# A change to a kernel

A Trainium2 kernel in Tile. Each change is traced through the code before it is run; then its result is given, and at the end why.

## The inputs

From the reference program:

~~~python
D_MODEL = 4096
BATCH = 1
SEQ = 256
DEPTH = 1
MIX_WIDTH = D_MODEL
ML_HEADS = 8
ML_DV = MIX_WIDTH // 2 // ML_HEADS
ML_DQK = ML_DV // 2
ML_WIDTH = ML_HEADS * ML_DV
ML_QK_WIDTH = ML_HEADS * ML_DQK
ML_CHUNK = 64
ML_CONV = 4
NSA_HEADS = 16
NSA_HD = (MIX_WIDTH - ML_WIDTH) // NSA_HEADS
NSA_GROUPS = 4
NSA_HPG = NSA_HEADS // NSA_GROUPS
NSA_WIDTH = NSA_HEADS * NSA_HD
NSA_KV_WIDTH = NSA_GROUPS * NSA_HD
CMP_STRIDE = 16
CMP_LEN = 2 * CMP_STRIDE
CMP_HIDDEN = 2 * NSA_HD
SEL_LEN = 64
SEL_TOPK = 16
SEL_QBLOCK = 64
WIN = 512
WIN_QBLOCK = 128
N_BRANCH = 3
REL_BUCKETS = 32
REL_MAX_DIST = 128
PLE_DIM = 256
EPS = 1e-6
NEG_INF = -1e30
FORCE_SCORE = 1e4
IN_SPLITS = (ML_QK_WIDTH, ML_QK_WIDTH, ML_WIDTH, ML_WIDTH, ML_WIDTH, ML_HEADS, ML_HEADS,
             NSA_WIDTH, NSA_KV_WIDTH, NSA_KV_WIDTH, NSA_KV_WIDTH, NSA_KV_WIDTH,
             NSA_KV_WIDTH, NSA_KV_WIDTH, NSA_HEADS * N_BRANCH, NSA_WIDTH)
IN_WIDTH = sum(IN_SPLITS)
_drawn_inputs = setup_inputs
def setup_inputs(seed: int = 0) -> dict:
    key = jax.random.key(seed)
    ks = jax.random.split(key, 20)
    L = DEPTH
    def nrm(k, shape, s):
        return s * jax.random.normal(k, shape, jnp.float32)
    return {
        'x': nrm(ks[0], (BATCH, SEQ, D_MODEL), 1.0),
        'p': nrm(ks[1], (DEPTH, BATCH, SEQ, PLE_DIM), 1.0),
        'norm_w': 1.0 + nrm(ks[2], (L, D_MODEL), 0.05),
        'w_in': nrm(ks[3], (L, D_MODEL, IN_WIDTH), D_MODEL ** -0.5),
        'ml_conv_w': nrm(ks[4], (L, ML_CONV, 2 * ML_QK_WIDTH), ML_CONV ** -0.5),
        'ml_i_bias': nrm(ks[5], (L, ML_HEADS), 0.1),
        'ml_f_bias': 3.0 + nrm(ks[6], (L, ML_HEADS), 0.5),
        'ml_head_norm_w': 1.0 + nrm(ks[7], (L, ML_HEADS, ML_DV), 0.05),
        'nsa_q_norm_w': 1.0 + nrm(ks[8], (L, NSA_HD), 0.05),
        'nsa_k_norm_w': 1.0 + nrm(ks[9], (L, N_BRANCH, NSA_HD), 0.05),
        'cmp_pe_k': nrm(ks[10], (L, CMP_LEN, NSA_HD), 0.1),
        'cmp_pe_v': nrm(ks[11], (L, CMP_LEN, NSA_HD), 0.1),
        'cmp_k_w1': nrm(ks[12], (L, CMP_LEN * NSA_HD, CMP_HIDDEN), (CMP_LEN * NSA_HD) ** -0.5),
        'cmp_k_w2': nrm(ks[13], (L, CMP_HIDDEN, NSA_HD), CMP_HIDDEN ** -0.5),
        'cmp_v_w1': nrm(ks[14], (L, CMP_LEN * NSA_HD, CMP_HIDDEN), (CMP_LEN * NSA_HD) ** -0.5),
        'cmp_v_w2': nrm(ks[15], (L, CMP_HIDDEN, NSA_HD), CMP_HIDDEN ** -0.5),
        'rel_bias': nrm(ks[16], (REL_BUCKETS, NSA_HEADS), 0.5),
        'w_out': nrm(ks[17], (L, MIX_WIDTH, D_MODEL), MIX_WIDTH ** -0.5),
        'ple_proj': nrm(ks[18], (L, PLE_DIM, D_MODEL), PLE_DIM ** -0.5),
        'ple_gate': nrm(ks[19], (L, D_MODEL, D_MODEL), D_MODEL ** -0.5),
    }
def setup_inputs(seed=0):
    import zlib
    import numpy as np
    out = dict(_drawn_inputs(seed))
    spreads = {}
    factors = {'ml_i_bias': 64.0,
     'ml_head_norm_w': 5.669,
     'nsa_q_norm_w': 8.0,
     'nsa_k_norm_w': 8.0,
     'cmp_pe_k': 8.0,
     'cmp_pe_v': 5.381,
     'rel_bias': 6.063}
    for name, (base, spread) in spreads.items():
        noise = np.random.default_rng([zlib.crc32(name.encode()), seed]).standard_normal(out[name].shape)
        drawn = base * np.exp(spread * noise) if base else spread * noise
        out[name] = __import__('jax').numpy.asarray(drawn.astype(out[name].dtype))
    for name, factor in factors.items():
        out[name] = (out[name] * factor).astype(out[name].dtype)
    return out
~~~

## The kernel

This version passes the check below. Parts that the changes do not touch are left out, as marked.

~~~python
from collections import deque
from contextlib import ExitStack
import numpy as np
import concourse.bass as bass
import concourse.tile as tile
from concourse import mybir
from concourse._compat import with_exitstack
from concourse.masks import make_identity
F32 = mybir.dt.float32
F32R = mybir.dt.float32r
AF = mybir.ActivationFunctionType
OP = mybir.AluOpType
AX = mybir.AxisListType
S = 256
D = 4096
EPS = 1e-6
NEG = -1e30
NCMP = 15
HD = 128
COLS = {"kc": 10256, "vc": 10768, "ks": 11280, "vs": 11792, "kw": 12304, "vw": 12816}
COLS.update({f"nq{i}": 8208 + 512 * i for i in range(4)})
COLS.update({f"mq{i}": 512 * i for i in range(2)})
COLS.update({f"mk{i}": 1024 + 512 * i for i in range(2)})
COLS.update({f"mv{i}": 2048 + 512 * i for i in range(4)})
GATES = [("nz", 0), ("nz", 1), ("mz", 0), ("mo", 0), ("mz", 1), ("mo", 1)]
GATE0 = {"nz": 13376, "mz": 6144, "mo": 4096}
PAIRS = [("kc", "vc"), ("ks", "kw"), ("vs", "vw"), ("mv0", "mv1"), ("mv2", "mv3")]
SINGLES = ["nq0", "nq1", "nq2", "nq3", "mq0", "mk0", "mq1", "mk1"]
P1, P2, P3, P4, P5 = range(-11, -6)
LOOK = 3
RAWB = 6
MIXED = (3, 5, 7, 9, 11, 13)
MORE = 1
def _plan(head, mixed, between, tail):
    p = [("C", k) for k in head]
    for m, k in zip(mixed, between):
        ms = m if isinstance(m, tuple) else (m,)
        p += [("a", x) for x in ms] + [("C", k)] + [("c", x) for x in ms]
    return p + [("C", k) for k in tail]
PROJ = [("p", 0), ("p", 1)]
# ... lines 41 to 52 stand in the diff
    "x": {9: ("sq", None), 11: ("pt", None), 3: ("qt", None), 5: ("qt", None), 1: ("b", 0)},
    "y": {3: ("qt", None), 5: ("qt", None), 7: ("sq", None), 13: ("pt", None), 9: ("b", 0), 11: ("b", 1), 1: ("a", 0)},
}
HOMES["r"] = HOMES["y"]
PLANS[-1] = PLANS[3] = SHIFT
PLANS[0] = _plan((0, 1, 2, 3, 4, 5, 6, 7), (9, 11, 13), (8, 10, 12), (14, 15))
PLANS[4] = PLANS[0][:8] + PROJ + PLANS[0][8:]
PLANS.update({g: _plan((0,), (), (), ()) + PROJ + _plan((1,), MIXED, (2, 4, 6, 8, 10, 12), (14, 15)) for g in (5, 6, 7)})
class Acc:
    def __init__(self, n):
        self.n, self.i, self.t = n, 0, None
@with_exitstack
def hymba_block(ctx: ExitStack, tc: tile.TileContext, a, out: bass.AP):
    nc = tc.nc
    MM = nc.tensor.matmul
    cp = ctx.enter_context(tc.tile_pool(name="consts", bufs=1))
    sm_ = ctx.enter_context(tc.tile_pool(name="smalls", bufs=1))
    wk = ctx.enter_context(tc.tile_pool(name="work", bufs=1))
    psp = ctx.enter_context(tc.tile_pool(name="psum", bufs=1, space=bass.MemoryType.PSUM))
    drp = ctx.enter_context(tc.tile_pool(name="dram", bufs=1, space=bass.MemoryType.DRAM))
    ctx.enter_context(tc.manual_schedule())
    def bank(bset, i, shape):
        if bset:
            return side(i, shape)
        return psp.tile(shape, F32, tag=f"mm{i // 2}", name=f"mm{i // 2}", bufs=2)
    def side(i, shape):
        return psp.tile(shape, F32, tag=f"sd{i}", name=f"sd{i}")
    def utile(shape):
        return wk.tile(shape, F32, tag="u", name="u", bufs=3)
    def sqtile(shape):
        return wk.tile(shape, F32, tag="sq", name="sq")
    def stile(shape):
        return wk.tile(shape, F32, tag="s", name="s", bufs=3)
    def pttile(shape):
        return wk.tile(shape, F32, tag="pt", name="pt", bufs=2)
    def small(shape, tag, bufs=2):
        return sm_.tile(shape, F32, tag=tag, name=tag, bufs=bufs)
    def const(name, shape):
        t = cp.tile(shape, F32, name=name + "_c")
        nc.gpsimd.dma_start(t, a[name])
        return t
    sm_.tile([128, 16], F32, name="pad")
    nw = cp.tile([128, 32], F32, name="nw")
    nc.scalar.dma_start(nw, a["nw"])
    warm = utile([128, 512])
    nc.vector.memset(warm, 0.0)
    nc.scalar.activation(warm[:, 0:1], warm[:, 1:2], AF.Copy)
    wps = side(3, [128, 512])
    for _ in range(3):
        MM(wps, warm[:, 128:256], warm, start=True, stop=True)
    idn = cp.tile([128, 128], F32, name="idn")
# ... lines 104 to 122 left out
    rt = cp.tile([128, 2], F32, name="rt")
# ... lines 124 to 128 left out
    kct = cp.tile([128, 4, NCMP], F32, name="kct")
    vcmp = wk.tile([128, 4, 128], F32, tag="vcmp", name="vcmp")
    mrow = cp.tile([8, 256], F32, name="mrow")
    gt = cp.tile([128, 3, 8], F32, name="gt")
    em = cp.tile([128, 2, 8], F32, name="em")
    hss = cp.tile([128, 2, 8], F32, name="hss")
    rr = cp.tile([128, 2, 8], F32, name="rr")
    mrow_d = drp.tile([8, 256], F32, name="mrow_d")
    rext_d = drp.tile([16, 384], F32, name="rext_d")
    fifo, urgent, dry = deque(), deque(), []
    shut = [None]
    behind = deque()
    done = set()
    def step(queues=None):
        for queue in queues or (urgent, fifo):
            while queue:
                try:
                    next(queue[0])
                    return True
                except StopIteration:
                    queue.popleft()
        return False
    def step_dry():
        for g in list(dry):
            got = next(g, g)
            if got is g:
                dry.remove(g)
            elif got == "wait":
                continue
            return True
        return False
    def require(flag):
        n = 0
        while flag not in done:
            n += 1
            assert (step() or step_dry()) and n < 10000, flag
    def rsqrt(dst, src, n):
        nc.scalar.activation(dst, src, AF.Sqrt, scale=1.0 / n, bias=epst[0:dst.shape[0]])
        nc.vector.reciprocal(dst, dst)
    def scaled(dst, ps, t, eng):
        if eng:
            nc.scalar.activation(dst, ps, AF.Copy, scale=rt[:, t:t + 1])
        else:
            nc.vector.tensor_scalar(dst, ps, rt[:, t:t + 1], None, op0=OP.mult)
    nat = [None] * 4
    def t_rms():
        ssq = small([128, 2, 4], "ssq")
        def load(j):
            nat[j] = wk.tile([128, 2, 1024], F32, tag=f"nat{j % 2}", name=f"xn{j}")
            nc.sync.dma_start(nat[j], a["x"][:, j * 1024:(j + 1) * 1024].rearrange("(t p) c -> p t c", p=128))
        while "x15" not in done:
# ... lines 180 to 193 stand in the diff
        nc.vector.tensor_reduce(ss, ssq, axis=AX.X, op=OP.add)
        yield
        rsqrt(rt, ss, D)
        nc.vector.tensor_scalar(cw, knw, qnw[:, 0:1], HD ** -0.5, op0=OP.mult, op1=OP.mult)
        done.add("rt")
        yield
    def t_onehot():
        held["oh"] = wk.tile([33, 864], F32, tag="sq", name="oh")
        nc.gpsimd.dma_start(held["oh"], a["onehot"])
        yield
    def t_tables():
        oh = held.pop("oh")
        p0 = side(0, [16, 384])
        MM(p0, rel33, oh[:, 0:384], start=True, stop=True)
        p1 = side(1, [128, 15, 16])
        for c in range(15):
            i0 = 384 + 128 - 16 * c - 31 + 255
            MM(p1[:, c, :], oh[:, i0:i0 + 128], rel33, start=True, stop=True)
            if c % 5 == 4:
                yield
        rext = stile([16, 384])
        nc.vector.tensor_copy(rext, p0)
        nc.gpsimd.dma_start(rext_d, rext)
        nc.vector.tensor_copy(biasc[:, 0:15], p1)
        yield
    def evac_u(ps, flag):
        u = utile([128, 2, 512])
        scaled(u[:, 0], ps[0], 0, True)
        scaled(u[:, 1], ps[1], 1, False)
        done.add(flag)
        return u
    def transposed(u, t):
        p = side(t, [128, 4, 128])
        for i in range(4):
            nc.tensor.transpose(p[:, i, :], u[:, t, i * 128:(i + 1) * 128], idn)
        return p
    held = {}
    def t_c2(us):
        for kv in range(2):
            u = us[1 - kv]
            ct = wk.tile([128, 4, 256], F32, tag="qt", name="ct", bufs=2)
            held[f"c{kv}"] = ct
            pp = [transposed(u, 0), transposed(u, 1)]
            yield
            nc.scalar.activation(ct[:, :, 0:128], pp[0], AF.Copy)
            nc.vector.tensor_copy(ct[:, :, 128:256], pp[1])
            yield
        done.add("ct")
    xq = [None] * 4
    def t_xp():
        while "ct" not in done:
            yield "wait"
# ... lines 246 to 266 left out
    def t_small_a():
# ... lines 268 to 276 left out
        dry.append(t_onehot())
        yield
    def t_small_b():
# ... lines 280 to 315 left out
        nc.scalar.activation(em, p[:, 3:5, :], AF.Exp, scale=-1.0)
        yield
    def normed(u):
# ... lines 319 to 325 left out
        nc.scalar.activation(ss, ss, AF.Sqrt, scale=1.0 / HD, bias=epst)
# ... lines 327 to 330 left out
    def t_kk(us):
# ... lines 332 to 338 left out
        def root(br):
            nc.scalar.activation(ss[br], ss[br], AF.Sqrt, scale=1.0 / HD, bias=epst)
# ... lines 341 to 344 left out
        def keep(br, pp):
            kh, kl = held["kh"], held["kl"]
            c = cw[:, br + 1:br + 2]
            for t in range(2):
                r = slice(t * 128, (t + 1) * 128)
                nc.scalar.activation(kh[:, :, br, r], pp[t], AF.Copy, scale=c)
# ... lines 351 to 382 left out
    def t_cmp_b():
# ... lines 384 to 416 left out
        nc.scalar.activation(kn, pk, AF.Copy, scale=ss[0:60, 0:1])
# ... lines 418 to 424 left out
    def t_evac(ps, flag):
        held[flag] = evac_u(ps, flag)
        unread.append(flag)
        yield
    def t_nq(flag, g):
# ... lines 430 to 508 left out
        def bias_max(i):
            h, t = units[i]
            n = 128 * (t + 1)
            sb[i] = stile([128, 2, n])
            nc.vector.tensor_tensor(sb[i], psd[i], tb.pop(i)[:, n - 1::-1][:, None, :].to_broadcast([128, 2, n]), op=OP.add)
            mx[i] = small([128, 2], "mx2", 3)
            nc.vector.tensor_reduce(mx[i], sb[i], axis=AX.X, op=OP.max, negate=True)
        def expo(i):
            sums[i] = small([128, 2], "sm2", 3)
            for b in range(2):
                nc.scalar.activation(sb[i][:, b], sb[i][:, b], AF.Exp, bias=mx[i][:, b:b + 1],
                                     accum_out=sums[i][:, b:b + 1])
        def coef(i):
            h, t = units[i]
            nc.vector.reciprocal(sums[i], sums[i])
            nc.vector.tensor_mul(sums[i], sums[i], sg4[:, t, 4 * g + h, 1:3])
        def scale(i):
            for b in range(2):
                nc.scalar.activation(sb[i][:, b], sb[i][:, b], AF.Copy, scale=sums[i][:, b:b + 1])
        def trans(i):
            h, t = units[i]
            psd[i] = side(1, [128, 2, t + 1, 128])
            for b in range(2):
                for s in range(t + 1):
                    nc.tensor.transpose(psd[i][:, b, s, :], sb[i][:, b, s * 128:(s + 1) * 128], idn)
        def copy_pt(i):
            h, t = units[i]
            ptb[i] = pttile([128, 2, t + 1, 128])
            nc.vector.tensor_copy(ptb[i], psd[i])
        def pv(i):
            h, t = units[i]
            if h == 0:
                o[t] = side(2 + t, [128, 4, 128])
            for b in range(2):
                for s in range(t + 1):
                    MM(o[t][:, h, :], ptb[i][:, b, s, :], v[:, s, b, g * 128:(g + 1) * 128],
                       start=(h == 0 and b == 0 and s == 0), stop=False)
            if h == 3:
                MM(o[t].rearrange("p h d -> p (h d)"), cm["pct"][:, t, :], cm["bd"].rearrange("p h d -> p (h d)"),
                   start=False, stop=True)
        def out_t(t):
            nc.scalar.activation(y[:, t, (g % 2) * 512:(g % 2) * 512 + 512], o[t].rearrange("p h d -> p (h d)"), AF.Copy)
        def at(f, i):
            if 0 <= i < 8:
                f(i)
        branch = compressed()
        for i in range(11):
            at(scores, i)
            at(trans, i - 2)
            next(branch, None)
            at(pv, i - 3)
# ... lines 560 to 568 stand in the diff
                y = nat[2 + g // 2]
                out_t(0)
            if i == 10:
                out_t(1)
                done.add(f"nq{g}")
            yield
    def t_mqk(flag, k, j):
        u = held.pop(flag)
        pp = [transposed(u, 0), transposed(u, 1)]
        unread.remove(flag)
        c = utile([128, 4, 264])
        nc.gpsimd.memset(c[:, :, 0:3], 0.0)
        yield
        nc.scalar.activation(c[:, :, 3:131], pp[0], AF.Copy)
        nc.vector.tensor_copy(c[:, :, 131:259], pp[1])
        yield
        acc = sqtile([128, 4, 256])
        for h in range(4):
            w = cwt[:, 8 * k + 4 * j + h]
            nc.vector.tensor_scalar(acc[:, h], c[:, h, 0:256], w[:, 0:1], None, op0=OP.mult)
            for i in range(1, 4):
                nc.vector.scalar_tensor_tensor(acc[:, h], c[:, h, i:i + 256], w[:, i:i + 1], acc[:, h],
                                               op0=OP.mult, op1=OP.add)
            yield
        r = wk.tile([128, 4, 256], F32, tag="qt", name="mqk", bufs=2)
        nc.scalar.activation(r, acc, AF.Silu)
        held[f"m{k}"] = r
        yield
    def t_mlstm(j):
        q, k, v = held["m0"], held["m1"], held[f"mv{j}"]
        mbs = {}
        def load_m(hl):
            mbs[hl] = wk.tile([128, 2, 128], F32, tag="tb", name="mb", bufs=3)
            nc.gpsimd.dma_start(mbs[hl], bass.AP(tensor=mrow_d.tensor, offset=mrow_d.offset + (4 * j + hl) * 256,
                                                 ap=[[0, 128], [1, 256]]))
        for hl in range(2):
            load_m(hl)
        y = nat[j] = wk.tile([128, 2, 1024], F32, tag=f"nat{j}", name=f"y{j}")
        yield
        st = [{} for _ in range(4)]
        def scores(hl):
            ps = st[hl]["ps"] = side(hl % 2, [128, 3, 128])
            MM(ps[:, 0:2, :].rearrange("p a b -> p (a b)"), k[:, hl, 0:128], q[:, hl, :], start=True, stop=True)
            MM(ps[:, 2, :], k[:, hl, 128:256], q[:, hl, 128:256], start=True, stop=True)
        def decay(hl):
            h, mb = 4 * j + hl, mbs.pop(hl)
            if hl + 2 < 4:
                load_m(hl + 2)
            w = st[hl]["w"] = stile([128, 3, 128])
            tm = st[hl]["tm"] = stile([128, 2, 128])
            nc.vector.tensor_tensor(tm, mb, future[:, None, :].to_broadcast([128, 2, 128]), op=OP.add)
            nc.scalar.activation(w[:, 1], mb[:, 1], AF.Exp, bias=gt[:, 1, h:h + 1], scale=-1.0)
        def decay2(hl):
            h, w, tm = 4 * j + hl, st[hl]["w"], st[hl]["tm"]
            nc.scalar.activation(w[:, 0], tm[:, 0], AF.Exp, bias=gt[:, 0, h:h + 1], scale=-1.0)
            nc.scalar.activation(w[:, 2], tm[:, 1], AF.Exp, bias=gt[:, 2, h:h + 1], scale=-1.0)
# ... lines 625 to 633 left out
        def normal(hl):
# ... lines 635 to 643 left out
            for t in range(2):
                nc.scalar.activation(jk[:, t], n[t][:, 0:256], AF.Square, scale=dn[:, t:t + 1],
                                     accum_out=hss[:, t, h:h + 1])
                nc.scalar.activation(y[:, t, hl * 256:hl * 256 + 256], n[t][:, 0:256], AF.Copy, scale=dn[:, t:t + 1])
# ... lines 648 to 662 left out
    def mixed_tiles(kp, which):
        tag, i = HOMES[which][kp]
        if tag == "pt":
            return [wk.tile([128, 4, 128], F32R, tag="pt", name="cb", bufs=2) for _ in range(2)]
# ... lines 667 to 673 left out
    def t_mix(kps, flag, after=None, gap=0):
        f = {}
        while after and after not in done:
            yield "wait"
        for i in range(len(kps) + 1):
            if i:
                nc.vector.tensor_sub(cb[flag, kps[i - 1]][1], f[i - 1], cb[flag, kps[i - 1]][0])
                done.add(f"{flag}{kps[i - 1] // 2}m")
            if i == len(kps):
                return
            c, b = kps[i] // 2, 2 * (kps[i] % 2)
            v = f[i] = stile([128, 4, 128])
            nc.vector.tensor_add(v.rearrange("p a t -> p (a t)"), sh[c][:, b:b + 2].rearrange("p k t -> p (k t)"),
                                 sl[c][:, b:b + 2].rearrange("p k t -> p (k t)"))
            for _ in range(1 + gap):
                yield
            nc.vector.tensor_sub(v[:, 3:0:-2], v[:, 1::-1], v[:, 3:0:-2])
            nc.vector.tensor_sub(v[:, 0], v[:, 0], v[:, 3])
            nc.vector.tensor_sub(v[:, 2], v[:, 2], v[:, 0])
            for _ in range(1 + gap):
                yield
            cb[flag, kps[i]] = mixed_tiles(kps[i], flag)
            nc.scalar.activation(cb[flag, kps[i]][0], v, AF.Copy)
            yield
    def t_stat(chunks, weighted, bset=1, pace=2, pause=0):
        def chunk(c, col0, gate, flag):
# ... lines 700 to 709 left out
            for half in range(2):
                p, hs = pp[half], slice(2 * half, 2 * half + 2)
                w = [hnw[:, col0 // 128 + 2 * half + i:col0 // 128 + 2 * half + i + 1] for i in range(2)] if scales else None
                if 2 * c + half in MIXED and c >= 4:
                    f[half] = stile([128, 4, 128])
                    if scales:
                        for i in range(2):
                            nc.scalar.activation(f[half][:, 2 * i:2 * i + 2].rearrange("p a t -> p (a t)"), p[:, i],
                                                 AF.Copy, scale=w[i])
# ... lines 719 to 722 left out
                if scales:
                    for i in range(2):
                        nc.scalar.activation(sh[c][:, 2 * half + i], p[:, i], AF.Copy, scale=w[i])
# ... lines 726 to 757 left out
        while under_way or waiting:
            for _ in range(len(under_way)):
                g = under_way.popleft()
                if next(g, g) is not g:
                    under_way.append(g)
            if waiting and pause <= 0 and waiting[0][2] in done:
                g = chunk(*waiting.popleft())
                next(g)
                under_way.append(g)
# ... lines 767 to 770 left out
    def gemm_unit(src, mm, pre=None, post=None, kind="wide"):
        units.append(dict(src=src, mm=mm, pre=pre, post=post, kind=kind))
    ngroup = [0]
    evq = []
    def wide_group(name, w, stat_flag, post, marks=None, after=None):
# ... lines 776 to 778 left out
        evq.append(flag)
# ... lines 780 to 806 left out
    def add(*gens):
        fifo.extend(gens)
    xraw = {}
    def split_x(k):
# ... lines 811 to 814 left out
        nc.scalar.activation(sh[c][:, kk], x, AF.Copy, scale=nw[:, k:k + 1])
        nc.vector.scalar_tensor_tensor(sl[c][:, kk], x, nw[:, k:k + 1], sh[c][:, kk],
                                       op0=OP.mult, op1=OP.subtract)
    def evac(ps, flag):
        while len(unread) > 1:
            assert step()
        urgent.append(t_evac(ps, flag))
    def p1_post(name):
        kind, i = name[:2], int(name[2:])
        def post(ps, flag):
# ... lines 825 to 829 left out
            if name == "nq3":
                dry.append(t_mix((9, 11), "w", "nq3"))
                dry.append(t_mix((3, 5), "w", "nq3"))
            if name == "mk0":
                add(t_mlstm(0))
                dry.append(t_mix((13, 7), "w", "ml0"))
        return post
    def small_group():
# ... lines 838 to 840 left out
        evq.append(flag)
# ... lines 842 to 844 left out
        for u in range(4):
# ... lines 846 to 850 left out
            gemm_unit(a["w_small"][u], mm, pre if u == 0 else None,
                      (lambda: urgent.append(t_fold(box["ps"], flag))) if u == 3 else None, kind="narrow")
    cbox = {}
    def cmp_unit(u):
# ... lines 855 to 859 left out
        def mm(raw, _):
# ... lines 861 to 866 left out
        gemm_unit(a["w1"][u], mm, pre, (lambda: urgent.append(t_cmp_a(cbox["ps"]))) if u == 15 else None, kind="raw")
# ... lines 868 to 891 left out
        nc.vector.scalar_tensor_tensor(nd[:, 1, 512:1024], p7, -1.0, nd[:, 1, 512:1024], op0=OP.mult, op1=OP.add)
        done.add(f"oth{g}")
        yield
        nc.vector.tensor_add(nd[:, 1, 0:512], nd[:, 1, 0:512], v)
        nc.vector.tensor_add(nd[:, :, 512:1024], nd[:, :, 512:1024], x[:, None, :].to_broadcast([128, 2, 512]))
        done.add(f"mix{g}")
        yield
    def t_x1_own(g, own):
        while f"mix{g}" not in done:
            yield
        for j in range(2):
            for t in range(2):
                c = nat[g][:, t, 512 - 512 * j:1024 - 512 * j]
                nc.vector.tensor_add(c, own[t][j].t, c)
        done.add(f"own{g}")
        yield
    dst, same = {}, {}
    def t_in_oth(g, oth):
        p1, q5, q6, p7 = (o.t for o in oth)
        same[g] = (lambda x: x.rearrange("p (h d) -> p h d", d=256)) if g in (P4, P5) else (lambda x: x)
        f = same[g]
        if g in (P1, P2):
            us = held[f"u{g}"] = [utile([128, 2, 512]), utile([128, 2, 512])]
            d = dst[g] = lambda j, t: us[j][:, t]
        elif g == P3:
            kept = held["v"] = wk.tile([128, 2, 2, 512], F32, tag="b", name="vsw")
            d = dst[g] = lambda j, t: kept[:, t, 1 - j]
        else:
            n = g - P4
            mv = wk.tile([128, 2080], F32, tag="ab"[n], name="mv")
            kept = held[f"mv{n}"] = mv[:, 0:2056].rearrange("p (t h d) -> p t h d", t=2, h=4)
            nc.gpsimd.memset(kept[:, :, :, 256:257], 1.0)
            d = dst[g] = lambda j, t: kept[:, t, 2 - 2 * j:4 - 2 * j, 0:256]
        x, v = stile([128, 512]), stile([128, 512])
        nc.scalar.activation(x, q6, AF.Copy)
        nc.scalar.activation(d(1, 0), f(p1), AF.Copy)
        nc.vector.tensor_sub(v, p1, x)
        yield
        nc.vector.tensor_sub(d(0, 0), f(q5), f(v))
        nc.vector.tensor_add(d(1, 1), f(p7), f(v))
        yield
        nc.vector.scalar_tensor_tensor(d(0, 1), f(p7), -1.0, d(0, 0), op0=OP.mult, op1=OP.add)
        done.add(f"oth{g}")
        done.add(f"mix{g}")
        yield
    def t_in_own(g, own):
        while f"mix{g}" not in done:
            yield
        d, f = dst[g], same[g]
        for j in range(2):
            for t in range(2):
# ... lines 943 to 948 stand in the diff
            yield
        if g == P1:
            add(t_c2(held.pop(f"u{g}")), t_small_a())
            dry.extend([t_xp(), t_mix((1,), "u", "xq3")])
        elif g == P2:
            add(t_tables(), t_kk(held.pop(f"u{g}")))
        elif g == P4:
# ... lines 956 to 962 stand in the diff
        tmp = utile([128, 2, 512])
        x, v = us[0][:, 0], tmp[:, 1]
        nc.scalar.activation(tmp[:, 0], q6, AF.Copy)
        nc.scalar.activation(us[1][:, 0], p1, AF.Copy)
        nc.vector.tensor_sub(v, p1, tmp[:, 0])
        yield
        nc.vector.tensor_sub(x, q5, v)
        nc.vector.tensor_add(us[1][:, 1], p7, v)
        yield
        nc.vector.scalar_tensor_tensor(us[0][:, 1], p7, -1.0, x, op0=OP.mult, op1=OP.add)
        done.add(f"oth{g}")
        done.add(f"mix{g}")
        yield
    def t_out_own(g, own, us, pj):
        while f"mix{g}" not in done:
            yield
        x1 = nat[g - 4]
        if g == 7:
            parts = [(j, t, c) for j in range(2) for t in range(2)
                     for c in ((slice(0, 256), slice(256, 512)) if t and j else (slice(0, 512),))]
            for i in range(len(parts) + 1):
                if i < len(parts):
                    j, t, c = parts[i]
                    nc.vector.tensor_add(us[j][:, t, c], own[t][j].t[:, c], us[j][:, t, c])
                    nc.scalar.activation(us[j][:, t, c], us[j][:, t, c], AF.Sigmoid)
                if i:
                    j, t, c = parts[i - 1]
                    w, c0 = us[j][:, t, c], 512 - 512 * j + c.start
                    n = c.stop - c.start
                    nc.vector.tensor_tensor(w, w, pj[:, j, t, c], op=OP.mult)
                    nc.vector.tensor_add(w, w, x1[:, t, c0:c0 + n])
                    nc.sync.dma_start(out[t * 128:(t + 1) * 128, 3072 + c0:3072 + c0 + n], w)
            done.add("own7")
            return
        for j in range(2):
            for t in range(2):
                nc.vector.tensor_add(us[j][:, t], own[t][j].t, us[j][:, t])
        done.add(f"own{g}")
        yield
        for j in range(2):
            u = us[j]
            nc.scalar.activation(u, u, AF.Sigmoid)
            nc.vector.tensor_tensor(u, u, pj[:, j], op=OP.mult)
            yield
            c0 = 512 - 512 * j
            nc.vector.tensor_add(u, u, x1[:, :, c0:c0 + 512])
            nc.gpsimd.dma_start(out[:, (g - 4) * 1024 + c0:(g - 4) * 1024 + c0 + 512].rearrange("(t p) c -> p t c", p=128), u)
            yield
    def t_gate_own(g, own, us):
        while f"mix{g}" not in done:
            yield
        for j in range(2):
            for t in range(2):
                nc.vector.tensor_add(us[j][:, t], own[t][j].t, us[j][:, t])
        done.add(f"own{g}")
# ... lines 1018 to 1020 left out
        for j in range(2):
            u, c0 = us[j], 512 - 512 * j
            for t in range(2):
                nc.scalar.activation(u[:, t], u[:, t], AF.Sigmoid if kind == "mo" else AF.Silu, scale=rt[:, t:t + 1])
# ... lines 1025 to 1032 left out
                nc.vector.tensor_tensor(y[:, :, c0:c0 + 512], y[:, :, c0:c0 + 512], u, op=OP.mult)
            yield
    def emit(seq):
        for acc, s, m in seq:
            MM(acc.t, s, m, start=acc.i == 0, stop=acc.i == acc.n - 1)
            acc.i += 1
    def pair_group(g, w, stat):
        plan = PLANS[g]
        bset = g % 2 if g >= -6 else 0
        mixset = "u" if g < P5 else "w" if g == P5 else stat
        before = evq[-2:]
        evq.extend([f"own{g}"] * 2)
        nC, nM = (sum(1 for kind, _ in plan if kind == x) for x in "Ca")
        own = [[Acc(6 * nC + (0 if (t, j) == (1, 0) else 3 * nM)) for j in range(2)] for t in range(2)]
        oth = [Acc(3 * nM) for _ in range(4)]
        us, pj, raw, left, tail = [], {}, {}, {c: 2 for c in range(8)}, []
        def start():
            if g <= -6:
                for flag in before:
                    require(flag)
            else:
                require(f"oth{g - 1}")
            if g in (0, 4):
                require(f"{stat}1")
            for i, (t, j) in enumerate(((0, 0), (1, 0), (0, 1), (1, 1))):
                own[t][j].t = bank(bset, i, [128, 512])
        def start_oth():
            if g < -6:
                while fifo:
                    step([fifo])
                shut[0] = f"oth{g}"
            else:
                require(f"own{g - 1}" if g > -6 else "ml1")
            require(f"{stat}7")
            if g >= 4:
                require(f"pj{g}")
            for i in range(4):
                oth[i].t = bank(1 - bset, i, [128, 512])
        def blocks(kp):
            c, b = kp // 2, 2 * (kp % 2)
            return lambda k, t: (sh[c][:, b + k, t * 128:(t + 1) * 128], sl[c][:, b + k, t * 128:(t + 1) * 128])
        def product(acc, st, hi, lo):
            return [(acc, st[0], hi), (acc, st[1], hi), (acc, st[0], lo)]
        def both(*products):
            emit([p for ps in zip(*products) for p in ps])
        def mixed(kp, i):
            s = mixset if (mixset, kp) in cb else "w"
            return cb[s, kp][0][:, i], cb[s, kp][1][:, i]
        def new_activations(g, chunks, b):
            if g < 0:
                add(t_stat([(c, (c * 512 + 2048) % 4096, f"p1_{c}", f"y{c}") for c in chunks], range(16), b, pace=1 + b, pause=1 - b))
# ... lines 1084 to 1090 stand in the diff
                if not left[kp // 2]:
                    done.add(f"p{1 + (g == 3)}_{kp // 2}")
        first, first_a = [True], [True]
        def unit(src, split, mm, kp=None, opens=False, post=None):
            def pre():
                if first[0]:
                    start()
                    first[0] = False
                if kp is not None:
                    require(f"{mixset}{kp // 2}m" if opens else f"{stat}{kp // 2}")
                if opens and first_a[0]:
                    start_oth()
                    first_a[0] = False
            units.append(dict(src=src, mm=mm, pre=pre, post=post, kind="pair", split=split))
        def sums(kp, k):
            r0, r = raw[kp]
            if k == 0:
                nc.vector.tensor_add(r0[:, 1], r0[:, 1], r0[:, 0])
                nc.vector.tensor_add(r0[:, 0], r0[:, 0], r[:, 0])
            else:
                nc.vector.tensor_add(r[:, 0], r[:, 0], r0[:, 1])
                nc.vector.tensor_add(r[:, 1], r[:, 1], r[:, 0])
        opened = deque()
        def split_and_sum(r, kp=None):
            hl = split_all(r)
            if opened and opened[0][0] != kp:
                sums(*opened.popleft())
            return hl
        def c_unit(kp, k, last):
            split = split_and_sum
            def mm(hi, lo):
                bl = blocks(kp)
                if last:
                    tail.append((bl, k, hi, lo))
                    if len(tail) < (4 if g == 7 else 2):
                        return
                    if g < -6:
                        for j in range(2):
                            for bl, k_, hi, lo in tail:
                                both(*(product(own[t][j], bl(k_, t), hi[:, j], lo[:, j]) for t in range(2)))
                        return
                    order = [(t, j) for j in range(2) for t in range(2)]
                    seq = [(b, i) for b in order[0:2] for i in range(3)] + [(b, 3) for b in order[0:2]]
                    for (t, j), i in seq + [(b, i) for b in order[2:4] for i in range(4)]:
                        bl, k_, hi, lo = tail[i]
                        emit(product(own[t][j], bl(k_, t), hi[:, j], lo[:, j]))
                    return
                for j in range(2):
                    both(*(product(own[t][j], bl(k, t), hi[:, j], lo[:, j]) for t in range(2)))
            def post():
# ... lines 1141 to 1143 left out
        def a_units(kp):
# ... lines 1145 to 1147 left out
            def split2(r):
                raw[kp].append(r)
                opened.extend(((kp, 0), (kp, 1)))
# ... lines 1151 to 1153 left out
            def mm2(hi, lo):
                both(product(own[0][0], mixed(kp, 2), hi[:, 0], lo[:, 0]),
                     product(own[0][1], blocks(kp)(1, 0), hi[:, 1], lo[:, 1]))
            unit(w[kp, 0], split1, mm1, kp, True)
            unit(w[kp, 1], split2, mm2, kp, True)
        def c_units(kp, last):
# ... lines 1160 to 1162 left out
            def mm2(hi, lo):
                both(product(oth[2], mixed(kp, 0), hi[:, 0], lo[:, 0]),
                     product(own[1][1], blocks(kp)(1, 1), hi[:, 1], lo[:, 1]))
            def post():
                finish(kp)
                if last:
                    urgent.append(t_in_oth(g, oth) if g < -6 else t_x1_oth(g, oth) if 0 <= g < 4 else t_out_oth(g, oth, us))
                    if g in (-1, 3):
                        new_activations(g, range(2), 0)
            unit(None, lambda _: split_and_sum(raw[kp][0], kp), mm1)
            unit(None, lambda _: split_and_sum(raw[kp][1], kp), mm2, post=post)
        def p_unit(j):
            box = {}
            def pre():
                require("p")
                require(f"own{g - 1}")
# ... lines 1179 to 1197 left out
            units.append(dict(src=a["ple_proj"][2 * (g - 4) + 1 - j], mm=mm, pre=pre, post=lambda: urgent.append(t_pj()),
                              kind="pair", split=lambda r: split_all(r)))
        marks = max(i for i, (kind, _) in enumerate(plan) if kind == "c")
        for i, (kind, kp) in enumerate(plan):
            if kind == "C":
                for k in range(2):
                    if g == P3 and i < 4:
# ... lines 1205 to 1222 left out
        def end():
            if fin:
                fin()
            if g < -6:
                urgent.append(t_in_own(g, own))
                require(f"own{g}")
            elif g < 0:
                urgent.append(t_gate_own(g, own, us))
            elif g < 4:
                urgent.append(t_x1_own(g, own))
            else:
                urgent.append(t_out_own(g, own, us, pj[0]))
# ... lines 1235 to 1246 left out
    for g in (P1, P2, P3, P4):
        pair_group(g, a["w_ip"][g - P1], "x")
        if g == P1:
# ... lines 1250 to 1252 left out
    pair_group(P5, a["w_ip"][P5 - P1], "x")
# ... lines 1254 to 1268 left out
            for j in range(2):
                nc.sync.dma_start(raws[n][:, j], units[n]["src"][:, j])
        else:
            nc.sync.dma_start(raws[n], units[n]["src"])
    held_raw = [0]
    def split_tiles():
        return (wk.tile([128, 2, 512], F32R, tag="whi", name="whi", bufs=LOOK + 1),
                wk.tile([128, 2, 512], F32R, tag="wlo", name="wlo", bufs=LOOK + 1))
    def split_all(r, keep=False):
        hi, lo = split_tiles()
        nc.scalar.activation(hi, r, AF.Copy)
        nc.vector.tensor_sub(lo, r, hi)
        held_raw[0] -= not keep
        return hi, lo
    def split_one(r):
        hi, lo = split_tiles()
        nc.scalar.activation(hi[:, 0], r[:, 1], AF.Copy)
        nc.vector.tensor_sub(lo[:, 0], r[:, 1], hi[:, 0])
        return hi, lo
    def split(n):
        r = raws.pop(n, None)
        if n == 0:
            hi, lo = split_tiles()
            for j in range(2):
                split_x(j)
                nc.scalar.activation(hi[:, j], r[:, j], AF.Copy)
                nc.vector.tensor_sub(lo[:, j], r[:, j], hi[:, j])
            splits[n] = (hi, lo)
            held_raw[0] -= 1
            return
        if n < 16:
            split_x(2 * n)
            split_x(2 * n + 1)
            if n == 15:
                done.add("x15")
        if units[n]["kind"] == "raw":
            splits[n] = (r, None)
        elif units[n]["kind"] == "narrow":
            hl = wk.tile([128, 8, 128], F32R, tag="whi", name="whl", bufs=LOOK + 1)
            nc.scalar.activation(hl[:, :, 0:64], r, AF.Copy)
            nc.vector.tensor_sub(hl[:, :, 64:128], r, hl[:, :, 0:64])
            splits[n] = (hl, None)
            held_raw[0] -= 1
        elif units[n]["kind"] == "pair":
            splits[n] = units[n]["split"](r)
        else:
            splits[n] = split_all(r)
    N = len(units)
    loads = deque(n for n in range(N) if units[n]["src"] is not None)
    def load_some():
        while loads and held_raw[0] < RAWB:
# ... lines 1320 to 1326 stand in the diff
    for n in range(N):
        un = units[n]
        late = un.get("late")
        if n + LOOK < N and not late:
            split(n + LOOK)
        while behind:
            behind.popleft()()
        load_some()
        if un["pre"]:
            un["pre"]()
        un["mm"](*splits.pop(n))
        if un["kind"] == "raw":
            held_raw[0] -= 1
        if un["post"]:
            un["post"]()
        if late:
            split(n + LOOK)
        if n >= 3:
            step([urgent])
            if shut[0] is None or shut[0] in done:
                step([fifo])
            step_dry()
    while step() or step_dry():
        pass
def _bucket(dist):
    n = np.maximum(dist, 0)
    nf = np.maximum(n, 1).astype(np.float32)
    large = 16 + (np.log(nf / np.float32(16)) / np.float32(np.log(8.0)) * np.float32(16)).astype(np.int32)
    return np.where(n < 16, n, np.minimum(large, 31))
def _onehot():
    d = np.concatenate([np.arange(384) - 128, np.arange(480) - 255])
    o = np.zeros((33, d.size), np.float32)
    o[np.where(d < 0, 32, _bucket(d)), np.arange(d.size)] = 1.0
    return o
def _blocks(w, cols):
    k = w.shape[0]
    o = np.empty((len(cols), k // 256, 128, 2, 512), w.dtype)
    for g, c in enumerate(cols):
        b = w[:, c:c + 512]
        o[g] = b.reshape(k // 256, 2, 128, 512).transpose(0, 2, 1, 3)
    return o
def _pairs(w):
    return np.ascontiguousarray(w.reshape(16, 2, 128, -1, 2, 512)[:, :, :, :, ::-1].transpose(3, 0, 1, 2, 4, 5))
def _layout(i):
    x = i["x"][0]
    w_in = i["w_in"][0]
    wide = [512 * n for n in range(8)]
    c = np.ascontiguousarray
    t = np.arange(256)[:, None]
    valid = (t >= 16 * np.arange(NCMP)[None] + 31).astype(np.float32)
    ar = {
# ... lines 1378 to 1417 left out
~~~

## The check

Each version is built for the chip and then run in the instruction-level simulator with its race detector on. The run must end, and the outputs must be finite and agree with the reference within bounds. A version can fail by a data race, a semaphore race, a deadlock, NaN or inf, wrong values, a read of memory that it has not written, or a refusal by the build. The simulator fills memory that was never written with NaN and refuses most reads of bytes that still belong to an earlier tile. Tile gives a tile its slot at its first write; tiles of one tag take their slots in the order in which the code first writes them, while other ready work may be reordered; a deadlock over slots is found when the kernel is built.

## Change 1, to the kernel above

~~~diff
--- before.py
+++ after.py
@@ -41,12 +41,14 @@
 FULL = _plan((0,), (3, 5, 7, (9, 11), 13, 1), (2, 4, 6, 8, 10, 12), (14, 15))
 SHIFT = _plan((0,), MIXED, (1, 2, 4, 6, 8, 10), (12, 14, 15))
 PLANS = {g: FULL for g in (-5, -4, -3, -2, 1, 2)}
-PLANS[P1] = _plan(range(9), (9, 11, 13), (10, 12, 14), (15,))
-PLANS[P2] = _plan((0, 1, 2, 4), (9, 11, 13, 3, 5), (6, 8, 10, 12, 14), (7, 15))
-PLANS[P3] = _plan((0, 1, 2, 4, 6, 8), (9, 11, 13, (3, 5)), (7, 10, 12, 14), (15,))
+PLANS[P1] = _plan(range(9), (9, 11), (10, 12), (13, 14, 15))
+PLANS[P2] = _plan((0, 1, 2, 4), (9, 11, 13, 3), (6, 8, 10, 12), (5, 7, 14, 15))
+PLANS[P3] = _plan((0, 1, 2, 4, 6, 8), (9, 11, (13, 3), 5), (7, 10, 12, 14), (15,))
 PLANS[P4] = _plan((0,), (9, 11, 13, 3, (5, 7), 1), (2, 4, 6, 8, 10, 12), (14, 15))
 PLANS[P5] = _plan((0, 1, 2, 4), (3, 5, (9, 11), 7, 13), (6, 8, 10, 12, 14), (15,))
-PLANS[-6] = _plan((0, 1, 2, 3, 4, 5, 6, 8), ((7, 9), (13, 11)), (10, 12), (14, 15))
+PLANS[-6] = _plan((0, 1, 2, 3, 4, 5, 6, 8), (7, 9, 13), (10, 11, 12), (14, 15))
+PLANS[-5] = _plan((0,), (7, 9, 13, (11, 3), 5, 1), (2, 4, 6, 8, 10, 12), (14, 15))
+PLANS[1] = _plan((0,), (9, 11, 13, (3, 5), 7, 1), (2, 4, 6, 8, 10, 12), (14, 15))
 HOMES = {
     "u": {9: ("nat2", 0), 11: ("nat2", 1), 13: ("nat3", 0), 7: ("nat3", 1), 3: ("a", 0), 5: ("a", 1), 1: ("qt", None)},
     "w": {9: ("nat1", 0), 11: ("nat1", 1), 3: ("b", 0), 5: ("b", 1), 13: ("a", 0), 7: ("a", 1)},
@@ -180,14 +182,13 @@
             yield "wait"
         load(0)
         yield "wait"
-        yield "wait"
         load(1)
         for j in range(4):
-            for _ in range(3):
+            for _ in range(2):
                 yield "wait"
             for t in range(2):
                 nc.scalar.activation(nat[j][:, t], nat[j][:, t], AF.Square, accum_out=ssq[:, t, j:j + 1])
-                yield
+            yield
             if j < 2:
                 load(j + 2)
         ss = small([128, 2], "ss")
@@ -560,9 +561,8 @@
             at(bias_max, i)
             at(copy_pt, i - 2)
             at(expo, i)
-            at(coef, i)
             if i < 8:
-                behind.append(lambda i=i: scale(i))
+                behind.append(lambda i=i: (coef(i), scale(i)))
             if i == 6:
                 if g % 2 == 0:
                     nat[2 + g // 2] = wk.tile([128, 2, 1024], F32, tag=f"nat{2 + g // 2}", name=f"y{2 + g // 2}")
@@ -943,6 +943,7 @@
                 nc.vector.tensor_add(d(j, t), f(own[t][j].t), d(j, t))
         done.add(f"own{g}")
         yield
+        assert "rt" in done
         for j in range(2):
             for t in range(2):
                 nc.scalar.activation(d(j, t), d(j, t), AF.Copy, scale=rt[:, t:t + 1])
@@ -956,7 +957,7 @@
             add(t_cmp_b(), t_small_b())
         elif g == P5:
             add(t_mlstm(1))
-            dry.extend([t_mix((9,), "x"), t_mix((11,), "x", "ml1"), t_mix((3, 5, 1), "x", "ml1")])
+            dry.extend([t_mix((9,), "x"), t_mix((11, 3, 5, 1), "x", "ml1", gap=1)])
     def t_out_oth(g, oth, us):
         p1, q5, q6, p7 = (o.t for o in oth)
         us[:] = [utile([128, 2, 512]), utile([128, 2, 512])]
@@ -1084,7 +1085,7 @@
             else:
                 add(t_stat([(c, c * 512, f"p2_{c}", f"r{c}") for c in chunks], (), b, pace=1 + b, pause=1 - b))
             if b:
-                add(t_mix((3, 5, 7, MORE), "y") if g < 0 else t_mix((3, 5, 7), "r", gap=1))
+                add(t_mix((3, 5, 7, MORE), "y", gap=2) if g < 0 else t_mix((3, 5, 7), "r", gap=2))
         def finish(kp):
             if g in (-1, 3):
                 left[kp // 2] -= 1
@@ -1320,7 +1321,7 @@
             held_raw[0] += 1
             load(loads.popleft())
     load_some()
-    dry.extend([t_rms(), t_mix((9, 11, 13), "u", "x15"), t_mix((3, 5, 7), "u", "rt")])
+    dry.extend([t_rms(), t_mix((9, 11), "u", "x15"), t_mix((13, 3, 5, 7), "u", "own-11")])
     for n in range(LOOK):
         split(n)
         load_some()
~~~

### Trace

1. The hunks, in order.
 - Plans for P1, P2, P3 and -6 are rewritten, and -5 and 1 leave FULL. Touched: `own`/`oth` counts, `cb` tiles, kept raws.
 - `t_rms`: fewer "wait" yields, and one yield per pair of squares (tags nat0, nat1, `ssq`).
 - `t_nq`: `coef` moves into the `behind` lambda (`sums`, tag sm2).
 - `t_in_own`: a Python assert on "rt".
 - After P5: x mixes 11, 3, 5, 1 become one generator with gap=1 (tags s, pt, qt, b).
 - y and r mixes: gap=2 (tag s).
 - Initial `dry`: u mixes become (9, 11) after x15 and (13, 3, 5, 7) after own-11.

2. Does every plan cover kp 0..15 once, given that `zip` drops surplus entries?
 - P1: 0..8, a/c 9 and 11 around 10 and 12, then 13, 14, 15, which is 16.
 - P2: 0,1,2,4 + 9,11,13,3 + 6,8,10,12 + 5,7,14,15 = 16.
 - P3: six heads + 9,11,13,3,5 + 7,10,12,14 + 15 = 16.
 - -6: 0..6 and 8, + 7,9,13 + 10,11,12 + 14,15 = 16.
 - -5: 0 + 7,9,13,11,3,5,1 + six + 14,15 = 16. Plan 1 likewise: 0 + 9,11,13,3,5,7,1 + six + 14,15.
 - Each mixed list has the length of its between list.

3. Do start and stop flags still match? `own` uses `6 * nC + (0 if (t, j) == (1, 0) else 3 * nM)` and `oth` uses `Acc(3 * nM)`. For P1 nC=14 and nM=2, giving own 90 (84 for (1,0)) and oth 6. Of the printed parts, mm2 of an `a` unit gives own[0][1] three products, and mm2 of a `c` unit gives own[1][1] three, once per mixed kp. The counts follow the plan, so `stop` falls on the last product of each bank. The bodies of mm1 are left out and not altered.

4. Does the sum queue cope with the moved double entries? In P3, (13,3) gives a13 a3 C12 c13 c3. `opened` holds (13,0),(13,1),(3,0),(3,1). The two C12 splits pop both 13 entries. The c13 splits see (3,·) in front, which differs from kp 13, and pop both. By c3 all four sums are emitted. A single entry, such as a9 C10 c9, pops its two in C10. The four kept raws stay below `RAWB = 6`, the same peak as the earlier (3,5) entry, with C and c units behind it that release them.

5. Is rt ready for the new assert? x15 is added by `split(15)` in trip n=12.
 - n=12: load(0). n=13: load(1) and a wait. n=14: a wait. n=15: both squares of j=0.
 - n=16: load(2). n=18: squares of j=1. n=19: load(3). n=21 and n=24: squares of j=2 and j=3.
 - n=25: the reduce. n=26: `rsqrt` and `done.add("rt")`.
 `t_rms` stands first in `dry`, so every `step_dry` reaches it. P1 has at least 14·2 + 2·4 = 36 units, and `t_in_own` is appended in its end. The assert holds, with rt emitted about nine trips before the scales that read it.

6. Are the nat0/nat1 reloads in order? load(2) follows the emitted squares of nat[0], and load(3) those of nat[1]. With one buffer per tag, each new tile's earlier readers are already emitted, and Tile provides the waits. Both t halves write their own `ssq` columns before the reduce.

7. Do u mixes arrive before their readers? P1 opens only 9 and 11, and `require("u4m")` and `require("u5m")` are served by the x15 generator. It cannot wait on P1 itself. P2 opens 13 and 3 after own-11, which P1's end enforces by `require(f"own{g}")`. Had P1 still listed 13, there would be a cycle; its plan makes 13 a plain C. P3 opens 5 and P4 opens 7; both stand in the same generator. Homes: 13 precedes 7 in nat3, and 3 precedes 5 in tag a, the order as before. The body that creates shared homes is left out.

8. Can `t_onehot` now be late for `held.pop("oh")` in `t_tables`, since the u mixes are ahead of it in `dry`? The four mixes cost about 3·4 + 1 = 13 real steps. P2 has 12·2 + 4·4 = 40 units, each with a `step_dry`, which leaves about 27 for `t_xp`, the mix of 1 and the one-hot load. `t_xp`'s body is left out. Under the old code rt came around n=36, so three mixes, nine steps, fell in this same stretch; the extra load is about three steps. No failure is visible.

9. Tag s has three slots: can a held f now block? `t_in_oth` takes x and v in one step, so only one f may be outstanding. The generator (13,3,5,7) gives real yields and stands before mix (1), so `step_dry` finishes it first; the two never hold f together under `step_dry`. By P2's last c, more than 13 dry steps have passed.
 For y with gap=2, f lives seven steps. `step` serves only `queue[0]`, so `t_stat` has ended when `t_mix` runs. An x1 group that adds x and v makes three. The next f comes only after `tensor_sub(cb..., f[i-1], ...)`, so slot n is free for n+3. Two such groups cannot fit within seven trips.

10. x mixes: do the readers keep up? -6 opens 7, 9 and 13; 7 and 13 use the "w" fallback. How x3m and x6m get done is left out, but the old -6 plan also opened both. -5 opens 11, 3, 5, 1 in exactly the generator's order, and `require` steps `dry` as needed. Its wait is on ml1, and `start_oth` of -6 already requires ml1, so nothing later is awaited. Pt, qt and b0 are written after ml1, when q, k and mv1 have had their last reads emitted. One merged generator holds one f instead of possibly two.

11. y and r: group 0 opens only 9, 11, 13. Group 1 now opens those first and 3 fourth, so the slower mix has more time, and `require("y1m")` forces it anyway. Groups 5 to 7 open r3 first, after all of group 4.

12. `coef` late: does anything read `sums[i]` or `sb[i]` between? `scale(i)` is the sole printed reader of the coefficient and follows `coef(i)` in the same tuple. `behind` is drained at the next unit, before `trans(i)` two steps later. `i=i` binds the index. Several steps inside one `require` would already have displaced `scale` in the old form, and `coef` adds no earlier deadline. The operands (a [128,2] SBUF reciprocal, then a multiply with `sg4`) are unchanged and legal on VectorE.

13. Weighing: coverage, counts, flags and the rt order close. The riskiest new access is u13 in P2, closed by `require(f"own{g}")` at P1's end together with the P1 plan that no longer opens 13. The residual risk is slot or dry-order pressure from `t_xp` and `t_kk`, whose lines are left out. The forecast is a pass.

Verdict before the run: it passes the check (chance of passing: 86 in 100).

### Result

The version passed the check.

## Why change 1 passed

A near version read memory that it had not written, or went out of bounds:

~~~text
RuntimeError: Attempt to read data for sbuf tensor rt_113 (id: 22) accessed memory that's uninitialized
~~~

From that version to this one:

~~~diff
--- before.py
+++ after.py
@@ -44,5 +44,5 @@
 PLANS[P1] = _plan(range(9), (9, 11), (10, 12), (13, 14, 15))
 PLANS[P2] = _plan((0, 1, 2, 4), (9, 11, 13, 3), (6, 8, 10, 12), (5, 7, 14, 15))
-PLANS[P3] = _plan((0, 1, 2, 4, 6), (9, 11, (13, 3), (5, 7)), (8, 10, 12, 14), (15,))
+PLANS[P3] = _plan((0, 1, 2, 4, 6, 8), (9, 11, (13, 3), 5), (7, 10, 12, 14), (15,))
 PLANS[P4] = _plan((0,), (9, 11, 13, 3, (5, 7), 1), (2, 4, 6, 8, 10, 12), (14, 15))
 PLANS[P5] = _plan((0, 1, 2, 4), (3, 5, (9, 11), 7, 13), (6, 8, 10, 12, 14), (15,))
@@ -183,12 +183,11 @@
         load(0)
         yield "wait"
-        yield "wait"
         load(1)
         for j in range(4):
-            for _ in range(3):
+            for _ in range(2):
                 yield "wait"
             for t in range(2):
                 nc.scalar.activation(nat[j][:, t], nat[j][:, t], AF.Square, accum_out=ssq[:, t, j:j + 1])
-                yield
+            yield
             if j < 2:
                 load(j + 2)
@@ -945,4 +944,5 @@
         done.add(f"own{g}")
         yield
+        assert "rt" in done
         for j in range(2):
             for t in range(2):
~~~

The tightest point is the first read of `rt`, in the scales of `t_in_own` for P1. Cutting P1 to mixes 9 and 11 shortens it from 38 units (13·2 + 3·4) to 36 (14·2 + 2·4). By the printed lines, its last unit is n=35.

A trip runs `post`, then `step([urgent])`, then `step_dry()`. P1's end does `require(f"own{g}")`, so the urgent step of trip 35 most likely emits `scale=rt[:, t:t + 1]`.

With the near version's three waits per j, the extra wait before `load(1)` and a yield per square, counting from `load(0)` at n=12 puts the reduce at n=34 and `rsqrt(rt, ss, D)` in the dry step of n=35. That is just after the urgent read. The message names `rt_113` as uninitialized; it does not name the reader.

The kernel before the change had the same slow yields. Its P1 ran to n=37, so `rt` came first.

Here `for _ in range(2)`, the removed wait and the single `yield` per pair put `rt` at n=26, nine trips early. `assert "rt" in done` checks that order during construction and writes nothing.

The rule comes from the code's emission order and the message: Tile orders a read after a write already emitted, and cannot supply a write that comes later.

On a chip. No chip run of this version is shown, and a pass in the simulator leaves that open.

The trace in hindsight. The forecast was right. Step 5 decided it: its trips, `rt` at n=26 and 36 units recount correctly. Step 13 ranked u13 as the riskiest access, though the near run shows the `rt` read to be the narrow one.

Step 8 has one loose number and one false one. "rt came around n=36": the printed yields give n=35. "three mixes, nine steps": three mixes cost 3·3 + 1 = 10, since a finished generator also uses a dry step. The extra of three stands. Step 10's "instead of possibly two" is false but harmless: `step_dry` returns at the first real yield, so the old (11) generator would have finished before (3, 5, 1) took its first f.

Steps 3, 7, 8 and 10 partly rested on left-out bodies. The pass settles for the checker the doubts about `t_xp`, the late one-hot load and the slots of tag s.

To carry over. When a plan loses units or a background generator is repaced, count trips to both the emission of a shared value and its first consumer, including the order of urgent and dry steps within one trip.
